# A change to a kernel

A Trainium2 kernel in raw Bass for eight cores. Each change is traced through the code before it is run; then its result is given, and at the end why.

## The inputs

From the reference program:

~~~python
D_MODEL = 1024
BATCH = 8
SEQ = 2048
DEPTH = 1
DEC_BATCH = 128
DEC_SEQ = 8
PAST_LEN = 16384
RET_HEADS = 4
RET_DK = 128
RET_DV = 128
RET_QK_W = RET_HEADS * RET_DK
RET_V_W = RET_HEADS * RET_DV
RET_CHUNK = 128
ROPE_BASE = 10000.0
SSM_W = D_MODEL // 2
SSM_GROUP = 16
SSM_GROUPS = SSM_W // SSM_GROUP
SSM_STATE = 64
DT_MIN = 1e-3
DT_MAX = 1e-1
D_FF = 4 * D_MODEL
N_BRANCH = 2
EPS = 1e-6
IN_SPLITS = (RET_QK_W, 2 * RET_QK_W, 2 * RET_QK_W + RET_V_W, 2 * RET_QK_W + 2 * RET_V_W,
             2 * RET_QK_W + 2 * RET_V_W + SSM_W, 2 * RET_QK_W + 2 * RET_V_W + SSM_W + D_MODEL)
IN_COLS = 2 * RET_QK_W + 2 * RET_V_W + SSM_W + N_BRANCH * D_MODEL
def setup_inputs(seed: int = 0) -> dict:
    key = jax.random.key(seed)
    ks = jax.random.split(key, 28)
    f32 = jnp.float32
    nrm = lambda k, shape, s: jax.random.normal(k, shape, f32) * s
    n_idx = jnp.arange(SSM_STATE, dtype=f32)
    lam_re = -0.5 + nrm(ks[10], (DEPTH, SSM_GROUPS, SSM_STATE), 0.01)
    lam_im = math.pi * n_idx[None, None, :] + nrm(ks[11], (DEPTH, SSM_GROUPS, SSM_STATE), 0.01)
    log_dt = jax.random.uniform(ks[12], (DEPTH, SSM_GROUPS), f32, math.log(DT_MIN), math.log(DT_MAX))
    return {
        'x_prompt': nrm(ks[0], (BATCH, SEQ, D_MODEL), 1.0),
        'x_sample': nrm(ks[1], (DEC_BATCH, DEC_SEQ, D_MODEL), 1.0),
        'c_prompt': nrm(ks[2], (BATCH, D_MODEL), 1.0),
        'c_sample': nrm(ks[3], (DEC_BATCH, D_MODEL), 1.0),
        'state_ret': nrm(ks[4], (DEPTH, DEC_BATCH, RET_HEADS, RET_DK, RET_DV), 1.0),
        'state_ssm_re': nrm(ks[5], (DEPTH, DEC_BATCH, SSM_GROUPS, SSM_STATE), 0.5),
        'state_ssm_im': nrm(ks[6], (DEPTH, DEC_BATCH, SSM_GROUPS, SSM_STATE), 0.5),
        'w_ada': nrm(ks[7], (DEPTH, D_MODEL, 6 * D_MODEL), D_MODEL ** -0.5),
        'b_ada': nrm(ks[8], (DEPTH, 6 * D_MODEL), 0.02),
        'norm1_g': 1.0 + nrm(ks[9], (DEPTH, D_MODEL), 0.02),
        'norm2_g': 1.0 + nrm(ks[13], (DEPTH, D_MODEL), 0.02),
        'w_in': nrm(ks[14], (DEPTH, D_MODEL, IN_COLS), D_MODEL ** -0.5),
        'ssm_lambda_re': lam_re,
        'ssm_lambda_im': lam_im,
        'ssm_log_dt': log_dt,
        'ssm_b_re': nrm(ks[15], (DEPTH, SSM_GROUPS, SSM_STATE, SSM_GROUP), (2 * SSM_GROUP) ** -0.5),
        'ssm_b_im': nrm(ks[16], (DEPTH, SSM_GROUPS, SSM_STATE, SSM_GROUP), (2 * SSM_GROUP) ** -0.5),
        'ssm_c_re': nrm(ks[17], (DEPTH, SSM_GROUPS, SSM_GROUP, SSM_STATE), (2 * SSM_STATE) ** -0.5),
        'ssm_c_im': nrm(ks[18], (DEPTH, SSM_GROUPS, SSM_GROUP, SSM_STATE), (2 * SSM_STATE) ** -0.5),
        'ssm_d': nrm(ks[19], (DEPTH, SSM_GROUPS, SSM_GROUP), 1.0),
        'w_glu': nrm(ks[20], (DEPTH, SSM_W, SSM_W), SSM_W ** -0.5),
        'w_br': nrm(ks[21], (DEPTH, RET_V_W, D_MODEL), RET_V_W ** -0.5),
        'w_bs': nrm(ks[22], (DEPTH, SSM_W, D_MODEL), SSM_W ** -0.5),
        'w_out': nrm(ks[23], (DEPTH, D_MODEL, D_MODEL), D_MODEL ** -0.5),
        'w_up': nrm(ks[24], (DEPTH, D_MODEL, D_FF), D_MODEL ** -0.5),
        'w_down': nrm(ks[25], (DEPTH, D_FF, D_MODEL), D_FF ** -0.5),
        'norm_f_g': 1.0 + nrm(ks[26], (D_MODEL,), 0.02),
    }
~~~

## The kernel

This version passes the check below. Parts that the changes do not touch are left out, as marked.

~~~python
import math
from contextlib import ExitStack
import numpy as np
import concourse.bass as bass
import concourse.mybir as mybir
from concourse.bass_utils import run_bass_kernel_spmd
F32 = mybir.dt.float32
BF16 = mybir.dt.bfloat16
I32 = mybir.dt.int32
AF = mybir.ActivationFunctionType
ALU = mybir.AluOpType
MUL, ADD, SUB = ALU.mult, ALU.add, ALU.subtract
# ... lines 13 to 17 left out
NT = 17
PD = 8
# ... lines 20 to 64 left out
    for T in range(NT):
# ... lines 66 to 93 left out
def build_program(cd):
# ... lines 95 to 138 left out
    with es:
        def sem(name):
            return es.enter_context(nc.semaphore(name))
        PS = es.enter_context(nc.psum_tensor("PS", [128, 4096], F32))
# ... lines 143 to 157 left out
        SL = AR.alloc([2, 16], F32)
        L8 = AR.alloc([3, 16], F32)
        seqp = AR.alloc([16], F32)
        ct0 = AR.alloc([2, 8], F32)
        ct1 = AR.alloc([2, 8], F32)
# ... lines 163 to 191 left out
        rpow = AR.alloc([16, 64], F32)
# ... lines 193 to 202 left out
        Dsb = AR.alloc([2, 512], F32)
        H = AR.alloc([2, 512], F32)
        X = AR.alloc([2, 512], F32)
# ... lines 206 to 238 left out
        cr = AR.alloc([8, 128], BF16)
        msf = [AR.alloc([4, 128], F32) for _ in range(2)]
        mrg2 = [AR.alloc([8, 128], BF16) for _ in range(2)]
# ... lines 242 to 321 left out
        m_evB = sem("m_evB")
        m_A2 = sem("m_A2")
        d_gtb = sem("d_gtb")
        d_gts = [sem("d_gts%d" % i) for i in range(2)]
# ... lines 326 to 332 left out
        t_Kd = sem("t_Kd")
        t_Ka = sem("t_Ka")
# ... lines 335 to 345 left out
        n_hT = sem("n_hT")
# ... lines 347 to 349 left out
        d_wU = sem("d_wU")
# ... lines 351 to 370 left out
        r_retf = sem("r_retf")
        r_brt = sem("r_brt")
        r_retT = sem("r_retT")
        d_rts = [sem("d_rts%d" % i) for i in range(2)]
# ... lines 375 to 383 left out
        s_a = sem("s_a")
        s_X = sem("s_X")
        s_b = sem("s_b")
        s_car = sem("s_car")
        s_Q = sem("s_Q")
        s_Y = sem("s_Y")
        s_Z = sem("s_Z")
        s_f = sem("s_f")
        s_y = sem("s_y")
        s_gl = sem("s_gl")
# ... lines 394 to 423 left out
        p_cr = sem("p_cr")
        p_bs = sem("p_bs")
        p_ms = sem("p_ms")
        p_mrg = sem("p_mrg")
        p_out = sem("p_out")
        p_ba = sem("p_ba")
# ... lines 430 to 433 left out
        d_wdn = [d_wQK, d_wVG, d_wU, d_wG]
# ... lines 435 to 450 left out
        N_LDT, N_ANG, N_PW, N_WALL, N_CL = 2, 12, 34, 77, 89
# ... lines 452 to 458 stand in the diff
            return s_begun(it - 2)
# ... lines 460 to 468 left out
        def pe_program(e):
# ... lines 470 to 483 left out
            def front_1(T):
                if T == 0:
                    e.wait_ge(c_ident, 2)
                if T >= 1:
                    e.wait_ge(n_hT, T)
# ... lines 489 to 491 left out
            def qk_1(T):
                hT = hT2[T % 2]
                e.wait_ge(n_hT, T + 1)
                e.wait_ge(d_wQK, 16)
                for j in range(2):
# ... lines 497 to 500 left out
                    if s_begun(T - 1) is not None:
                        e.wait_ge(s_Dc, 2 * s_begun(T - 1) + 1 + j)
                        e.wait_ge(s_a, 2 * s_begun(T - 1) + 1 + j)
# ... lines 504 to 508 left out
            def vg_1(T):
                hT = hT2[T % 2]
                e.wait_ge(d_wVG, 16)
                for j in range(2):
                    if T >= 1:
                        if j == 0:
# ... lines 515 to 523 stand in the diff
                        e.wait_ge(e_gl, 1 + j)
# ... lines 525 to 527 left out
            def u_1(T):
                hT = hT2[T % 2]
                e.wait_ge(d_wU, 16)
# ... lines 531 to 540 left out
            def qkT_1(T):
                e.wait_ge(r_qr, 2 * T + 2)
                e.wait_ge(r_Rf, prompts_before(T))
                if T == PD + 1:
                    e.wait_ge(r_retf, PD + 1)
# ... lines 546 to 551 left out
            def retT_1(T, b):
                e.wait_ge(r_retf, T + 1)
# ... lines 554 to 560 left out
            def scores_1(T):
                e.wait_ge(r_qkT, T + 1)
                e.wait_ge(n_hT, min(T + 3, NT))
# ... lines 564 to 566 left out
            def ret_1(T):
                vb = vb_of(T)
                i = prompts_before(T)
                e.wait_ge(r_Pm, T + 1)
# ... lines 571 to 578 stand in the diff
                    if i >= 1:
# ... lines 580 to 607 left out
                ins.then_inc(r_bo, 1)
# ... lines 609 to 616 stand in the diff
                    for k in range(8):
                        ins = e.matmul(bank(7)[0:17, :], lhsT=cTb[:, k, :], rhs=w[:, k, :], start=k == 0, stop=k == 7)
                else:
                    for mi in range(4):
                        for k in range(8):
                            ins = e.matmul(bank(7)[:, mi * 17:(mi + 1) * 17], lhsT=w[:, k, mi * 128:(mi + 1) * 128], rhs=cTb[:, k, :], start=k == 0, stop=k == 7)
                ins.then_inc(m_mmB, 1)
            def tables_wst(part):
                e.wait_ge(t_dve, N_WALL)
                e.wait_ge(c_ident, 2)
                for gq in range(2):
                    e.wait_ge(r_rt, 2 * (part + 2) - 1 + gq)
                    for gi in range(8):
# ... lines 630 to 636 stand in the diff
                    e.wait_ge(r_vb, T + 1)
                else:
                    e.wait_ge(r_gs, T + 1)
                for gi in range(4):
                    g = kq * 4 + gi
                    hs = slice(64 * (g // 16), 64 * (g // 16) + 64)
                    gl = g % 16
                    o = bank(b)[0:16, gi * 128:(gi + 1) * 128]
                    e.matmul(o[:, 0:112], lhsT=EB[hs, 0, gl, :], rhs=Cl[hs, 0, gl, 1:8, :].rearrange("p l m -> p (l m)"), start=True, stop=False)
                    e.matmul(o[:, 0:112], lhsT=EB[hs, 1, gl, :], rhs=Cl[hs, 1, gl, 1:8, :].rearrange("p l m -> p (l m)"), start=False, stop=True)
                    e.matmul(o[:, 112:128], lhsT=EB[hs, 0, gl, :], rhs=Cr[hs, gl, :], start=True, stop=False)
                    ins = e.matmul(o[:, 112:128], lhsT=EB[hs, 1, gl, :], rhs=Cni[hs, gl, :], start=False, stop=True)
                ins.then_inc(t_K, 1)
            def state_S5(s, b):
                u, hf = s // 2, s % 2
                e.wait_ge(d_U8[hf], 16 * (u + 1))
                if s == 0:
                    e.wait_ge(t_wstc, 4)
                for part in range(2):
                    for gi in range(8):
                        gl = hf * 8 + gi
                        for gh in range(2):
                            hs = slice(64 * gh, 64 * gh + 64)
                            ins = e.matmul(bank(b + part)[hs, gi * 64:(gi + 1) * 64], lhsT=Wst[:, part, gl, hs], rhs=U8[hf][:, gh, gi, :], start=True, stop=True)
                    ins.then_inc(s_D, 1)
            def out_S5(s, b):
                hf = s % 2
                e.wait_ge(s_f, 5 * (s + 1))
                e.wait_ge(t_Tp, 4)
                e.wait_ge(t_CL, 2)
                H2 = ((0, slice(0, 64)), (1, slice(64, 128)))
                for gi in range(8):
                    gl = hf * 8 + gi
                    o = [bank(b + gh)[:, gi * 64:(gi + 1) * 64] for gh in range(2)]
                    for gh, hs in H2:
                        e.matmul(o[gh], lhsT=Toep[:, gh * 16 + gl, :], rhs=U8[hf][:, gh, gi, :], start=True, stop=False)
                    for gh, hs in H2:
                        e.matmul(o[gh], lhsT=CL[hs, 0, gl, :], rhs=Sprev[hs, 0, gi, :], start=False, stop=False)
                    for gh, hs in H2:
                        ins = e.matmul(o[gh], lhsT=CL[hs, 1, gl, :], rhs=Sprev[hs, 1, gi, :], start=False, stop=True)
                        if gi == 7:
                            ins.then_inc(s_y, 1)
# ... lines 679 to 688 left out
            def out_S5d():
# ... lines 690 to 692 left out
                H2 = ((0, slice(0, 64)), (1, slice(64, 128)))
# ... lines 694 to 710 left out
            for T in range(NT):
                if T + 1 < NT:
                    front_1(T + 1)
# ... lines 714 to 721 stand in the diff
                        e.wait_ge(p_tgl, T - 13)
# ... lines 723 to 729 left out
                if T >= 1:
# ... lines 731 to 739 stand in the diff
                    state_S5(s_begun(T), 0)
                if s_ended(T) is not None:
                    e.wait_ge(r_vb, T + 1)
                    e.wait_ge(r_gs, T + 1)
                    out_S5(s_ended(T), 2)
# ... lines 745 to 750 left out
            def gate_r(T):
# ... lines 752 to 754 left out
                for hh in range(2):
                    if T >= 1:
                        e.wait_ge(p_ms, 2 * (T - 1) + 1 + hh)
                    else:
                        e.wait_ge(r_rt, 2 * NT - 1 + hh)
                        if s_begun(16) is not None:
                            e.wait_ge(s_Dc, 2 * s_begun(16) + 1 + hh)
                            e.wait_ge(s_a, 2 * s_begun(16) + 1 + hh)
# ... lines 763 to 767 left out
            def gate_s(T):
                hT = hT2[(T + 1) % 2]
                for hh in range(2):
                    if T >= 1:
                        e.wait_ge(p_ts, 2 * (T - 1) + 1 + hh)
                    else:
                        e.wait_ge(r_vb, NT)
                        e.wait_ge(r_gs, NT)
                    if T >= 1 and s_begun(16 + T) is not None:
                        e.wait_ge(s_Dc, 2 * s_begun(16 + T) + 1 + hh)
                        e.wait_ge(s_a, 2 * s_begun(16 + T) + 1 + hh)
                    for mi in range(4):
# ... lines 780 to 782 left out
                    ins.then_inc(p_gs, 1)
# ... lines 784 to 791 stand in the diff
            def out_2(T):
                if T >= 1:
                    e.wait_ge(p_ba, T)
# ... lines 795 to 800 stand in the diff
                    for k in range(8):
                        ins = e.matmul(bank(6 + hf), lhsT=mrg2[T % 2][:, k, :], rhs=wout[:, k, hf * 512:(hf + 1) * 512], start=k == 0, stop=k == 7)
                ins.then_inc(p_out, 1)
            def branch_r(T):
                e.wait_ge(d_rtl[T % 2], 16 * (T // 2 + 1))
                e.wait_ge(d_wbr, 16)
                for hh in range(2):
                    if T >= 2 and hh == 0:
                        e.wait_ge(n_hT, NT + T - 1)
                    if hh == 1 and glu_of(17 + T)[0] is not None:
# ... lines 811 to 814 left out
                    if T == 0:
                        if hh == 0:
                            e.wait_ge(r_Rf, NT - 1)
                        else:
# ... lines 819 to 826 stand in the diff
                        m = hh * 4 + mi
# ... lines 828 to 830 left out
            def branch_s(T):
                u, j = unit_of(T)
                e.wait_ge(d_wbs, 16)
                if u is None:
                    e.wait_ge(p_ssmg, 9)
                    cb = (0, 1, 2, 3)
                    rhs = [ssmgd[:, c, :] for c in range(4)]
                else:
                    e.wait_ge(p_ssmg, n_glu(u, 3) + 1)
                    cb = CB
                    rhs = [ssmg[u % 2][:, c, :].rearrange("p (t n) -> p t n", t=8)[:, :, j * 16:(j + 1) * 16] for c in range(4)]
                for hh in range(2):
                    e.wait_ge(p_tr, 2 * T + 1 + hh)
                    for mi in range(4):
                        m = hh * 4 + mi
                        for kc in range(4):
                            ins = e.matmul(bank(hh)[:, mi * 128:(mi + 1) * 128], lhsT=wbs[:, cb[kc], m * 128:(m + 1) * 128], rhs=rhs[kc], start=kc == 0, stop=kc == 3)
                    ins.then_inc(p_bs, 1)
# ... lines 849 to 854 left out
            for T in range(NT):
                it = NT + T
                gate_r(T)
                if T == 0:
                    qkT_1(16)
# ... lines 860 to 874 stand in the diff
                        glu(glu_of(it)[0], glu_of(it)[1], 5)
                if T >= 1:
                    out_2(T - 1)
                gate_s(T)
# ... lines 879 to 893 stand in the diff
                e.wait_ge(d_h2[T % 2], 16 * (T // 2 + 1))
                for f4 in range(8):
# ... lines 896 to 900 left out
                    else:
                        e.wait_ge(p_cr, 2 * NT)
# ... lines 903 to 910 left out
            def down_F(T):
                e.wait_ge(f_ga, T)
                e.wait_ge(f_hid, 8 * T + 8)
                for hf in range(2):
# ... lines 915 to 917 left out
            def down_F01():
                e.wait_ge(p_ba, NT)
                e.wait_ge(n_hT, 2 * NT)
# ... lines 921 to 951 left out
        def act_program(e):
# ... lines 953 to 1041 left out
            def gelu_S5(s, b):
                for gh in range(2):
                    e.wait_ge(s_y, 2 * s + 1 + gh)
                    if s >= 1:
                        e.wait_ge(d_yw, 16 * s)
                    e.activation(out=yg[:, gh, :], in_=bank(b + gh), func=AF.Gelu_apprx_tanh).then_inc(s_gl, 1)
# ... lines 1048 to 1062 left out
            for T in range(NT):
# ... lines 1064 to 1081 left out
                if T in (1, 2):
                    for gq in range(2):
# ... lines 1084 to 1091 stand in the diff
                if T == 4:
                    e.wait_ge(t_dve, N_CL)
                    e.wait_ge(t_pool, N_POOL)
# ... lines 1095 to 1101 stand in the diff
                        e.copy(out=Toep[:, g, :].rearrange("p g (m l) -> p g m l", l=8), in_=Ttmp[:, g, :].rearrange("p g (l m) -> p g m l", l=8)).then_inc(t_Tp, 1)
                if s_begun(T) is not None:
                    Dsb_S5(s_begun(T), 0)
                if s_ended(T) is not None:
                    gelu_S5(s_ended(T), 2)
# ... lines 1107 to 1115 left out
            def tr_2(T):
                for hh in range(2):
                    e.wait_ge(p_gr, 2 * T + 1 + hh)
                    if T >= 1:
                        e.wait_ge(p_cr, 2 * (T - 1) + 1 + hh)
# ... lines 1121 to 1123 left out
            def ts_2(T):
                for hh in range(2):
                    e.wait_ge(p_gs, 2 * T + 1 + hh)
                    if T >= 1:
                        e.wait_ge(p_ms, 2 * (T - 1) + 1 + hh)
# ... lines 1129 to 1134 left out
            for T in range(NT):
# ... lines 1136 to 1144 left out
                if T >= 1:
                    if it == IT_GLUD:
                        tgl_2(8, 5)
                    elif glu_of(it)[0] is not None:
# ... lines 1149 to 1153 left out
                    sq_2(T - 1)
# ... lines 1155 to 1161 stand in the diff
                for f4 in range(8):
# ... lines 1163 to 1169 left out
            def end_F(T):
# ... lines 1171 to 1173 left out
                else:
                    e.wait_ge(p_mrg, 2 * NT)
# ... lines 1176 to 1186 left out
        def dve_program(e):
# ... lines 1188 to 1191 left out
            steps = [0]
# ... lines 1193 to 1272 left out
            def state_weights(hf):
                p, w, t = prods(hf, PW, EB[:, 0], EB[:, 1])
                o = [Wall[:, c, 8 * hf:8 * hf + 8, :].rearrange("p g (m l) -> p g l m", l=8) for c in range(2)]
                tt_(t[0], w[0], p[0], MUL)
                tt_(t[1], w[1], p[1], MUL)
                tt_(o[0], t[0], t[1], SUB)
                tt_(t[0], w[0], p[1], MUL)
                tt_(t[1], w[1], p[0], MUL)
                tt_(o[1], t[0], t[1], ADD)
            def out_weights(hf):
                p, w, t = prods(hf, PWr, Cr, Ci)
                o = [Cl[:, c, 8 * hf:8 * hf + 8].rearrange("p g l m -> p (g l m)") for c in range(2)]
                tt_(t[0], w[0], p[0], MUL)
                tt_(t[1], w[1], p[1], MUL)
                tt_(o[0], tL[0], tL[1], SUB)
                tt_(t[0], w[0], p[1], MUL)
                tt_(t[1], w[1], p[0], MUL)
                stt_(o[1], tL[0], -1.0, tL[1], MUL, SUB)
# ... lines 1291 to 1303 left out
            def mod_B(j):
# ... lines 1305 to 1387 left out
            def retf_1(T):
                e.wait_ge(r_rs4, T + 1)
                e.wait_ge(r_gs, T + 1)
                b = 4 if T == PD else 7
                for h in range(4):
                    ins = e.scalar_tensor_tensor(out=retf[:, h, :], in0=bank(b)[:, h * 128:(h + 1) * 128], scalar=stat[:, 16 + h:17 + h], in1=gs2[T % 2][:, h * 128:(h + 1) * 128], op0=MUL, op1=MUL)
                ins.then_inc(r_retf, 1)
            def glv(t, hf):
                return t[:, 8 * hf:8 * hf + 8, :].rearrange("p g n -> p (g n)")
            def rot_S5(s, b):
                hf = s % 2
                for part in range(2):
                    e.wait_ge(s_Dc, 2 * s + 1 + part)
                    if s >= 1:
                        e.wait_ge(s_f, 5 * s)
# ... lines 1403 to 1436 stand in the diff
                e.tensor_tensor(out=H, in0=Dsb, in1=glv(cosT, hf).unsqueeze(1).to_broadcast([128, 2, 512]), op=MUL).then_inc(s_Z, 1)
            def state_S5(s):
                u, hf = s // 2, s % 2
                g = slice(8 * hf, 8 * hf + 8)
                H4 = H.rearrange("p c (g n) -> p c g n", g=8)
                X4 = X.rearrange("p c (g n) -> p c g n", g=8)
# ... lines 1443 to 1446 left out
                if u == 0:
                    e.memset(Sprev[:, :, :, 0], 0.0).then_inc(s_f, 1)
                else:
                    e.wait_ge(s_f, 5 * (s - 1))
                    e.tensor_copy(out=Sprev[:, :, :, 0], in_=SL[:, :, g]).then_inc(s_f, 1)
                e.wait_ge(s_Z, s + 1)
                e.wait_ge(s_Y, 2 * s + 2)
                for part, op in ((0, SUB), (1, ADD)):
                    e.tensor_tensor(out=Sprev[:, part, :, 1:64], in0=H4[:, part, :, 0:63], in1=X4[:, part, :, 0:63], op=op).then_inc(s_f, 1)
                e.wait_ge(s_f, 5 * s + 3)
                if u >= 1:
                    e.wait_ge(s_car, 5 * (s - 1))
                for part, op in ((0, SUB), (1, ADD)):
                    e.tensor_tensor(out=SL[:, part, g], in0=H4[:, part, :, 63], in1=X4[:, part, :, 63], op=op).then_inc(s_f, 1)
            def decode_S5(first):
                l8 = [L8[:, i, :].unsqueeze(2).to_broadcast([128, 16, 16]) for i in range(3)]
                if first:
                    e.wait_ge(d_SD, 16)
                    e.tensor_tensor(out=sd0, in0=SD, in1=L8[:, 0, :].unsqueeze(1).unsqueeze(3).to_broadcast([128, 2, 16, 16]), op=MUL).then_inc(e_st, 1)
# ... lines 1466 to 1481 left out
            front_ms(1)
# ... lines 1483 to 1490 stand in the diff
                    e.wait_ge(d_hTs[PD % 2], 16 * (PD // 2))
# ... lines 1492 to 1506 stand in the diff
                        e.wait_ge(d_ssd, 16)
# ... lines 1508 to 1518 left out
                gs_1(T)
# ... lines 1520 to 1531 stand in the diff
                        e.tensor_tensor(out=Kb[0:16, kq * 4:(kq + 1) * 4, 112:128], in0=src[:, :, 112:128], in1=dd, op=ADD).then_inc(t_Kd, 1)
# ... lines 1533 to 1536 left out
                if T >= 1:
                    retf_1(T - 1)
                if s_begun(T) is not None:
                    rot_S5(s_begun(T), 0)
                if s_begun(T - 1) is not None:
# ... lines 1542 to 1545 left out
            def battn_2(T):
                e.wait_ge(p_out, T + 1)
# ... lines 1548 to 1551 left out
                e.tensor_tensor(out=battn, in0=PS[:, 512 * 6:512 * 8], in1=gtD if T == PD else gtP, op=MUL).then_inc(p_ba, 1)
            def cr_2(T):
                for hh in range(2):
                    e.wait_ge(p_br, 2 * T + 1 + hh)
                    if T >= 1:
# ... lines 1557 to 1562 stand in the diff
                    e.wait_ge(p_ts, 2 * T + 1 + hh)
                    if T >= 1:
                        e.wait_ge(p_mrg, 2 * (T - 1) + 1 + hh)
                    else:
# ... lines 1567 to 1579 stand in the diff
                    e.wait_ge(d_h2s, 16 * PD)
                    e.wait_ge(p_mrg, 2 * T)
                    e.wait_ge(m_A2, 4)
                    hT_dec(NT + PD, 4, msf[0].rearrange("p a b -> p (a b)"), A2, sh2, h2T, 3)
# ... lines 1584 to 1590 stand in the diff
                    u, m = glu_of(it)
                    gate_glu(n_glu(u, m), ssm[:, m, :], ssmg[u % 2][:, m, :])
                if T == 0:
                    Pm_1(16)
# ... lines 1595 to 1612 stand in the diff
                    front_xn(NT + T - 1)
# ... lines 1614 to 1675 left out
        def pool_program(e):
# ... lines 1677 to 1681 left out
            steps = [0]
# ... lines 1683 to 1713 left out
            cast_load(e, wU, w_in, d_wU, 2048, 2560)
# ... lines 1715 to 1723 left out
            def load_adaB(j):
                c0 = (2048, 2560, 5120, 5632, 3072, 3584, 4096, 4608)[j]
                if j >= 2:
                    e.wait_ge(m_mmB, j - 1)
# ... lines 1728 to 1735 stand in the diff
                for j in range(2):
# ... lines 1737 to 1743 left out
            def rs4_1(T):
                e.wait_ge(r_ms4, T + 1)
                if T >= 1:
                    e.wait_ge(r_retf, T)
                e.tensor_tensor(out=stat[:, 16:20], in0=stat[:, 12:16], in1=nhalf, op=ALU.pow).then_inc(r_rs4, 1)
            def glv(t, hf):
                return t[:, 8 * hf:8 * hf + 8, :].rearrange("p g n -> p (g n)")
            def sin_S5(s):
                for part in range(2):
                    e.wait_ge(s_Dc, 2 * s + 2 - part)
                    if s >= 1:
                        e.wait_ge(s_f, 5 * s)
                    e.tensor_tensor(out=X[:, part, :], in0=Dsb[:, 1 - part, :], in1=glv(sinT, s % 2), op=MUL).then_inc(s_X, 1)
            def unsin_S5(s):
                e.wait_ge(s_b, 2 * s + 2)
                e.wait_ge(s_Q, 2 * s + 2)
                for part in range(2):
                    e.tensor_tensor(out=X[:, part, :], in0=Dsb[:, 1 - part, :], in1=glv(sinT, s % 2), op=MUL).then_inc(s_Y, 1)
            for T in range(NT):
# ... lines 1763 to 1780 stand in the diff
                    e.wait_ge(r_oT, 1)
                    e.wait_ge(d_gts[0], 32)
                    e.wait_ge(d_gts[1], 32)
# ... lines 1784 to 1794 left out
                if s_begun(T - 1) is not None:
                    unsin_S5(s_begun(T - 1))
                if s_begun(T) is not None:
                    sin_S5(s_begun(T))
            def x1_2(T):
                n = NT + T
                e.wait_ge(p_ba, T + 1)
# ... lines 1802 to 1839 left out
        def sp_program(e):
# ... lines 1841 to 1877 left out
            def load_U8(s):
                u, hf = s // 2, s % 2
                e.wait_ge(d_uw, 16 * (u + 1))
                if u >= 1:
                    e.wait_ge(s_y, 2 * (s - 2) + 2)
                else:
                    e.wait_ge(d_kd, 32)
                    e.wait_ge(t_CL, 2)
                    e.wait_ge(t_pool, N_POOL)
                src = uTd_[u].rearrange("(q g) p n -> q p g n", q=2)
                e.dma_start(out=U8[hf].rearrange("p h g n -> p (h g) n"), in_=src[hf]).then_inc(d_U8[hf], 16)
            def store_yg(s):
                u, hf = s // 2, s % 2
                e.wait_ge(s_gl, 2 * s + 2)
                dst = ysd[u].rearrange("(q g) p n -> q p g n", q=2)
                e.dma_start(out=dst[hf], in_=yg.rearrange("p h (g n) -> p (h g) n", g=8)).then_inc(d_yw, 16)
# ... lines 1894 to 1900 left out
            def tables():
                e.wait_ge(t_Kd, 8)
                e.wait_ge(t_Ka, 8)
# ... lines 1904 to 1906 left out
                e.dma_start(out=kdd[:, :, 128:240], in_=zero).then_inc(d_kd, 16)
# ... lines 1908 to 1915 stand in the diff
                e.wait_ge(d_uDw, 16)
                e.dma_start(out=U8d, in_=uDd.rearrange("g p n -> p g n")).then_inc(d_U8d, 16)
            def store_gt(j):
                if j < 2:
                    e.wait_ge(m_A2, j + 1)
                else:
                    e.wait_ge(m_evB, j + 1)
                e.dma_start(out=gtd[j // 2][:, (j % 2) * 512:(j % 2) * 512 + 512], in_=gts[j % 2][0:17]).then_inc(d_gts[j % 2], 16)
            def load_hT(T):
                n = NT + T
                if T < 2:
                    e.wait_ge(r_u, n - 1)
                else:
                    e.wait_ge(p_gs, 2 * (T - 1))
                e.wait_ge(d_hTs[T % 2], 16 * (T // 2 + 1))
                e.wait_ge(d_hTs[n % 2], 16 * ((NT - 1 - n % 2) // 2 + 1))
                e.dma_start(out=hT2[n % 2].rearrange("p a b -> p (a b)"), in_=hTd[T]).then_inc(d_hTl[n % 2], 16)
            def load_ret(T):
                e.wait_ge(d_rts[T % 2], 16 * (T // 2 + 1))
                if T >= 2:
                    e.wait_ge(p_br, 2 * (T - 1))
                else:
                    e.wait_ge(r_rt, 2 * NT - 2)
                e.dma_start(out=rtl[T % 2].rearrange("p a b -> p (a b)"), in_=retd[T]).then_inc(d_rtl[T % 2], 16)
# ... lines 1940 to 1943 left out
            def store_h2(T):
                e.wait_ge(n_hT, NT + T + 1)
# ... lines 1946 to 1967 stand in the diff
# ... lines 1968 to 1971 left out
# ... lines 1972 to 1982 stand in the diff
# ... lines 1983 to 1985 left out
                if s_ended(T) is not None:
                    store_yg(s_ended(T))
# ... lines 1988 to 1996 left out
            load_hT(1)
            e.wait_ge(r_rt, 2 * NT)
            e.wait_ge(d_gts[0], 32)
            e.wait_ge(d_gts[1], 32)
            load_gt(0, 0, gtP, d_gt1)
            for T in range(NT):
                it = NT + T
                if T >= 1 and T + 1 < NT:
# ... lines 2005 to 2010 stand in the diff
                    load_U8(6)
                if it == 18:
# ... lines 2013 to 2017 left out
                    e.wait_ge(d_rts[1], 16 * 8)
# ... lines 2019 to 2023 left out
                if it == 21:
                    load_U8(7)
# ... lines 2026 to 2031 left out
                if s_ended(it) is not None:
                    store_yg(s_ended(it))
                if it == 24:
                    e.wait_ge(s_f, 40)
                    e.dma_start(out=o_ssp, in_=SL.rearrange("p c g -> p (c g)")).then_inc(d_ssp, 16)
# ... lines 2037 to 2186 left out
~~~

## The check

Each version is built for the chip and then run in the instruction-level simulator with its race detector on. The run must end, and the outputs must be finite and agree with the reference within bounds. A version can fail by a data race, a semaphore race, a deadlock, NaN or inf, wrong values, a read of memory that it has not written, or a refusal by the build. The simulator fills memory that was never written with NaN and refuses most reads of bytes that still belong to an earlier tile. The race detector takes semaphore waits and drains, with what follows from them, as order. Queue order serves between TensorE's matmuls and transposes, except in the row-tile case below; on another engine it does not order a compute instruction's write after an earlier compute instruction's read, whatever the distance. It also counts as data races, when nothing orders them, two engines on one PSUM bank and 32-partition quadrant, reads included; two matmuls from different row tiles of one tiling mode into one bank and quadrant; and two Pool instructions in which different Q7 cores both read or both write the same 16 partitions, the cores being counted from each operand's start partition. A wait on an engine's compute instruction covers its earlier compute instructions. Most reads of SBUF or PSUM bytes last written under another tensor's name are refused, padding included.

## Change 1, to the kernel above

~~~diff
--- before.py
+++ after.py
@@ -452,7 +452,7 @@
         N_POOL = 4 + 5 * 11 + 2
         def cast_load(e, dst3, src2, s, c0=0, c1=None):
             e.dma_start(out=dst3, in_=src2.rearrange("(k p) c -> p k c", p=128)[:, :, c0:c1], max_dma_last_dim=10240).then_inc(s, 16)
-        S_IT = [6, 8, 11, 13, 16, 18, 20, 22]
+        S_IT = [7, 9, 12, 14, 16, 18, 20, 22]
         def s_begun(it):
             return S_IT.index(it) if it in S_IT else None
         def s_ended(it):
@@ -515,9 +515,9 @@
                             e.wait_ge(r_vb, T)
                         else:
                             e.wait_ge(r_gs, T)
-                    if 3 <= T <= 6:
-                        e.wait_ge(t_Kd, 2 * (T - 3) + 1 + j)
-                        e.wait_ge(t_Ka, 2 * (T - 3) + 1 + j)
+                    if 4 <= T <= 7:
+                        e.wait_ge(t_Kd, 2 * (T - 4) + 1 + j)
+                        e.wait_ge(t_Ka, 2 * (T - 4) + 1 + j)
                     if s_ended(T - 1) is not None:
                         e.wait_ge(s_gl, 2 * s_ended(T - 1) + 1 + j)
                     if T == PD + 5:
@@ -571,8 +571,8 @@
                 e.wait_ge(r_vb, T + 1)
                 if T >= 1:
                     e.wait_ge(r_retf, T)
-                if T < 8:
-                    e.wait_ge(m_evB, T + 1)
+                if 1 <= T < 9:
+                    e.wait_ge(m_evB, T)
                 if 12 <= T <= 15:
                     e.wait_ge(p_tgl, T - 11)
                 if T != PD:
@@ -609,8 +609,7 @@
             def mod_B(j):
                 if j >= 1:
                     e.wait_ge(m_evB, j)
-                if j >= 1:
-                    e.wait_ge(r_retf, j)
+                e.wait_ge(r_retf, j + 1)
                 e.wait_ge(d_adaB[j % 2], 16 * (j // 2 + 1))
                 w = adaB[j % 2]
                 if j < 4:
@@ -630,7 +629,7 @@
                         ins = e.transpose(out=bankbf(gq)[:, gi * 128:(gi + 1) * 128], in_=Wall[:, part, gq * 8 + gi, :], identity=identb)
                     ins.then_inc(t_wst, 1)
             def tables_K(kq):
-                T = kq // 2 + 2
+                T = kq // 2 + 3
                 b = 2 + kq % 2
                 e.wait_ge(t_dve, N_CL)
                 if kq % 2 == 0:
@@ -714,8 +713,8 @@
                 qk_1(T)
                 if T >= 1:
                     qkT_1(T - 1)
-                if 1 <= T <= 8:
-                    mod_B(T - 1)
+                if 2 <= T <= 9:
+                    mod_B(T - 2)
                 if 13 <= T <= 16:
                     e.wait_ge(r_retf, T - 1)
                     if T >= 14:
@@ -731,9 +730,9 @@
                     ret_1(T - 1)
                 if T in (1, 2):
                     tables_wst(T - 1)
-                if 2 <= T <= 5:
-                    tables_K(2 * T - 4)
-                    tables_K(2 * T - 3)
+                if 3 <= T <= 6:
+                    tables_K(2 * T - 6)
+                    tables_K(2 * T - 5)
                 if s_begun(T) is not None:
                     for j in range(2):
                         e.wait_ge(r_rt, 2 * T + 1 + j)
@@ -784,8 +783,6 @@
             def front_2(T, b):
                 if b == 4:
                     e.wait_ge(p_cr, 2 * (T + 1) + 2)
-                    if s_ended(16 + T + 2) is not None:
-                        e.wait_ge(s_gl, 2 * s_ended(16 + T + 2) + 1)
                 else:
                     e.wait_ge(p_ms, 2 * NT)
                 front(NT + T, b)
@@ -795,6 +792,8 @@
                 else:
                     e.wait_ge(r_retf, NT)
                     e.wait_ge(r_retT, NT - 1)
+                if s_ended(17 + T) is not None:
+                    e.wait_ge(s_gl, 2 * s_ended(17 + T) + 2)
                 e.wait_ge(p_mrg, 2 * T + 2)
                 e.wait_ge(d_wout, 16)
                 for hf in range(2):
@@ -819,8 +818,6 @@
                             e.wait_ge(r_Pm, NT)
                     if T >= 1:
                         e.wait_ge(p_cr, 2 * (T - 1) + 1 + hh)
-                    if s_ended(16 + T) is not None:
-                        e.wait_ge(s_gl, 2 * s_ended(16 + T) + 1 + hh)
                     if T == 1 and hh == 0:
                         e.wait_ge(r_retT, NT)
                     for mi in range(4):
@@ -860,15 +857,11 @@
                     retT_1(15, 6)
                 if T == 1:
                     e.wait_ge(p_cr, 1)
-                    if s_ended(17) is not None:
-                        e.wait_ge(s_gl, 2 * s_ended(17) + 1)
                     retT_1(16, 4)
                 if T >= 2:
                     front_2(T - 2, 4)
                 if T >= 1 and (glu_of(it)[0] is not None or it == IT_GLUD):
                     e.wait_ge(p_cr, 2 * T)
-                    if s_ended(it - 1) is not None:
-                        e.wait_ge(s_gl, 2 * s_ended(it - 1) + 2)
                     if it == IT_GLUD:
                         glu_dec()
                     else:
@@ -879,15 +872,15 @@
                 if T == 0:
                     scores_1(16)
                     ret_1(16)
+                branch_s(T)
                 branch_r(T)
-                branch_s(T)
                 if s_begun(it) is not None:
                     for hh in range(2):
                         e.wait_ge(p_ts, 2 * T + 1 + hh)
                     state_S5(s_begun(it), 2)
                 if s_ended(it) is not None:
-                    e.wait_ge(p_cr, 2 * T + 2)
-                    out_S5(s_ended(it), 4)
+                    e.wait_ge(p_ba, T)
+                    out_S5(s_ended(it), 6)
             out_2(16)
             front_2(15, 0)
             def up_F(T):
@@ -1084,8 +1077,8 @@
                         i = 2 * (T - 1) + gq
                         e.wait_ge(t_wst, i + 1)
                         e.copy(out=Wst[:, T - 1, gq * 8:(gq + 1) * 8, :].rearrange("p g q -> p (g q)"), in_=bankbf(gq)).then_inc(t_wstc, 1)
-                if 2 <= T <= 5:
-                    for kq in (2 * T - 4, 2 * T - 3):
+                if 3 <= T <= 6:
+                    for kq in (2 * T - 6, 2 * T - 5):
                         e.wait_ge(t_Kd, kq + 1)
                         src = bank(2 + kq % 2)[0:16, :].rearrange("p (g c) -> p g c", g=4)
                         e.copy(out=Kb[0:16, kq * 4:(kq + 1) * 4, 0:112], in_=src[:, :, 0:112]).then_inc(t_Ka, 1)
@@ -1095,7 +1088,7 @@
                     e.wait_ge(t_wst, 4)
                     for part in range(2):
                         e.copy(out=CL[:, part].rearrange("p g (m l) -> p g m l", l=8), in_=Cl[:, part].rearrange("p g l m -> p g m l")).then_inc(t_CL, 1)
-                if T == 7:
+                if T == 8:
                     e.wait_ge(d_toep, 128)
                     for i in range(4):
                         g = slice(8 * i, 8 * i + 8)
@@ -1155,7 +1148,7 @@
                 if s_begun(it) is not None:
                     Dsb_S5(s_begun(it), 2)
                 if s_ended(it) is not None:
-                    gelu_S5(s_ended(it), 4)
+                    gelu_S5(s_ended(it), 6)
             front2_hT(15, 0)
             sq_2(16)
             def up_F(T):
@@ -1403,34 +1396,35 @@
                     else:
                         e.wait_ge(t_pool, N_POOL)
                     e.tensor_tensor(out=H[:, part, :], in0=bank(b + part), in1=glv(cosT, hf), op=MUL).then_inc(s_a, 1)
-            def scan_S5(s, first):
+            def inputs_S5(s):
                 u, hf = s // 2, s % 2
                 H4 = H.rearrange("p c (g n) -> p c g n", g=8)
-                if first:
-                    for part, op in ((0, ADD), (1, SUB)):
-                        e.wait_ge(s_X, 2 * s + 1 + part)
-                        e.wait_ge(s_a, 2 * s + 1 + part)
-                        e.tensor_tensor(out=H[:, part, :], in0=H[:, part, :], in1=X[:, part, :], op=op).then_inc(s_b, 1)
+                for part, op in ((0, ADD), (1, SUB)):
+                    e.wait_ge(s_X, 2 * s + 1 + part)
+                    e.wait_ge(s_a, 2 * s + 1 + part)
+                    e.tensor_tensor(out=H[:, part, :], in0=H[:, part, :], in1=X[:, part, :], op=op).then_inc(s_b, 1)
+                if u >= 1:
+                    g = slice(8 * hf, 8 * hf + 8)
+                    n0 = 5 * (s - 2)
+                    e.wait_ge(s_f, 5 * (s - 1))
+                    if n0 >= 1:
+                        e.wait_ge(s_car, n0)
+                    e.tensor_tensor(out=ct0, in0=SL[:, :, g], in1=L8[:, 0, g].unsqueeze(1).to_broadcast([128, 2, 8]), op=MUL).then_inc(s_car, 1)
+                    e.tensor_tensor(out=ct1[:, 0, :], in0=SL[:, 1, g], in1=L8[:, 2, g], op=MUL).then_inc(s_car, 1)
+                    e.tensor_tensor(out=ct1[:, 1, :], in0=SL[:, 0, g], in1=L8[:, 1, g], op=MUL).then_inc(s_car, 1)
+                    e.wait_ge(s_car, n0 + 3)
+                    e.tensor_tensor(out=ct0, in0=ct0, in1=ct1, op=ADD).then_inc(s_car, 1)
+                    e.wait_ge(s_car, n0 + 4)
+                    e.wait_ge(s_b, 2 * s + 2)
+                    e.tensor_tensor(out=H4[:, :, :, 0], in0=H4[:, :, :, 0], in1=ct0, op=ADD).then_inc(s_car, 1)
+            def scan_S5(s):
+                u, hf = s // 2, s % 2
+                for part in range(2):
+                    e.wait_ge(s_b, 2 * s + 1 + part)
                     if u >= 1:
-                        g = slice(8 * hf, 8 * hf + 8)
-                        n0 = 5 * (s - 2)
-                        e.wait_ge(s_f, 5 * (s - 1))
-                        if n0 >= 1:
-                            e.wait_ge(s_car, n0)
-                        e.tensor_tensor(out=ct0, in0=SL[:, :, g], in1=L8[:, 0, g].unsqueeze(1).to_broadcast([128, 2, 8]), op=MUL).then_inc(s_car, 1)
-                        e.tensor_tensor(out=ct1[:, 0, :], in0=SL[:, 1, g], in1=L8[:, 2, g], op=MUL).then_inc(s_car, 1)
-                        e.tensor_tensor(out=ct1[:, 1, :], in0=SL[:, 0, g], in1=L8[:, 1, g], op=MUL).then_inc(s_car, 1)
-                        e.wait_ge(s_car, n0 + 3)
-                        e.tensor_tensor(out=ct0, in0=ct0, in1=ct1, op=ADD).then_inc(s_car, 1)
-                        e.wait_ge(s_car, n0 + 4)
-                        e.wait_ge(s_b, 2 * s + 2)
-                        e.tensor_tensor(out=H4[:, :, :, 0], in0=H4[:, :, :, 0], in1=ct0, op=ADD).then_inc(s_car, 1)
-                part = 0 if first else 1
-                e.wait_ge(s_b, 2 * s + 1 + part)
-                if u >= 1:
-                    e.wait_ge(s_car, 5 * (s - 1))
-                e.wait_ge(s_X, 2 * s + 2)
-                e.tensor_tensor_scan(out=Dsb[:, part, :], data0=glv(rpow, hf), data1=H[:, part, :], initial=0.0, op0=MUL, op1=ADD).then_inc(s_Q, 1)
+                        e.wait_ge(s_car, 5 * (s - 1))
+                    e.wait_ge(s_X, 2 * s + 2)
+                    e.tensor_tensor_scan(out=Dsb[:, part, :], data0=glv(rpow, hf), data1=H[:, part, :], initial=0.0, op0=MUL, op1=ADD).then_inc(s_Q, 1)
             def unrot_S5(s):
                 hf = s % 2
                 e.wait_ge(s_Q, 2 * s + 2)
@@ -1483,8 +1477,6 @@
             mod_A()
             front_xn(1)
             state_weights(0)
-            state_weights(1)
-            assert steps[0] == N_WALL, steps
             for T in range(NT):
                 if T + 1 == PD:
                     e.wait_ge(r_u, PD - 1)
@@ -1492,15 +1484,15 @@
                     e.wait_ge(t_CL, 2)
                     hT_dec(PD, 5, htmp, A1, sh1, hT2[PD % 2], 0)
                 rot_1(T)
-                if T in (0, 1):
-                    out_weights(T)
-                    assert steps[0] == N_CL - 6 + 6 * T, steps
+                if T == 0:
+                    state_weights(1)
+                    assert steps[0] == N_WALL, steps
                 if s_ended(T) is not None:
                     state_S5(s_ended(T))
                 if s_begun(T - 1) is not None:
-                    scan_S5(s_begun(T - 1), True)
-                if 1 <= T <= 8:
-                    mod_B(T - 1)
+                    inputs_S5(s_begun(T - 1))
+                if 2 <= T <= 9:
+                    mod_B(T - 2)
                 if 13 <= T <= 16:
                     m = T - 13
                     if m == 0:
@@ -1520,12 +1512,15 @@
                 if T + 2 < NT:
                     front_xn(T + 2)
                 if s_begun(T - 1) is not None:
-                    scan_S5(s_begun(T - 1), False)
+                    scan_S5(s_begun(T - 1))
                 if T >= 1 and T - 1 != PD:
                     Rup_1(T - 1)
-                if 2 <= T <= 5:
+                if T in (1, 2):
+                    out_weights(T - 1)
+                    assert steps[0] == N_CL - 12 + 6 * T, steps
+                if 3 <= T <= 6:
                     e.wait_ge(d_s5p, 48)
-                    for kq in (2 * T - 4, 2 * T - 3):
+                    for kq in (2 * T - 6, 2 * T - 5):
                         e.wait_ge(t_K, kq + 1)
                         src = bank(2 + kq % 2)[0:16, :].rearrange("p (g c) -> p g c", g=4)
                         dd = dI[0:16, kq * 64:(kq + 1) * 64].rearrange("p (g m) -> p g m", g=4)
@@ -1557,6 +1552,13 @@
                         e.wait_ge(p_mrg, 2 * (T - 1) + 1 + hh)
                     b = bank(4 + hh).rearrange("p (a b) -> p a b", a=4)
                     e.scalar_tensor_tensor(out=cr[:, hh * 4:(hh + 1) * 4, :], in0=trb[:, hh * 4:(hh + 1) * 4, :], scalar=1.0, in1=b, op0=ADD, op1=MUL).then_inc(p_cr, 1)
+                    e.wait_ge(p_ms, 2 * T + 1 + hh)
+                    e.wait_ge(p_cr, 2 * T + 1 + hh)
+                    if T >= 2:
+                        e.wait_ge(p_out, T - 1)
+                    if T == 1:
+                        e.wait_ge(d_rts[0], 16 * 9)
+                    e.tensor_tensor(out=mrg2[T % 2][:, hh * 4:(hh + 1) * 4, :], in0=msf[hh], in1=cr[:, hh * 4:(hh + 1) * 4, :], op=ADD).then_inc(p_mrg, 1)
             def ms_2(T):
                 for hh in range(2):
                     e.wait_ge(p_bs, 2 * T + 1 + hh)
@@ -1567,13 +1569,6 @@
                         e.wait_ge(r_retf, NT)
                     b = bank(hh).rearrange("p (a b) -> p a b", a=4)
                     e.scalar_tensor_tensor(out=msf[hh], in0=tsb[:, hh * 4:(hh + 1) * 4, :], scalar=1.0, in1=b, op0=ADD, op1=MUL).then_inc(p_ms, 1)
-                    e.wait_ge(p_ms, 2 * T + 1 + hh)
-                    e.wait_ge(p_cr, 2 * T + 1 + hh)
-                    if T >= 2:
-                        e.wait_ge(p_out, T - 1)
-                    if T == 1:
-                        e.wait_ge(d_rts[0], 16 * 9)
-                    e.tensor_tensor(out=mrg2[T % 2][:, hh * 4:(hh + 1) * 4, :], in0=msf[hh], in1=cr[:, hh * 4:(hh + 1) * 4, :], op=ADD).then_inc(p_mrg, 1)
             for T in range(NT):
                 it = NT + T
                 if T == PD + 2:
@@ -1584,7 +1579,7 @@
                 if s_ended(it) is not None:
                     state_S5(s_ended(it))
                 if s_begun(it - 1) is not None:
-                    scan_S5(s_begun(it - 1), True)
+                    inputs_S5(s_begun(it - 1))
                 if it == IT_GLUD:
                     gate_glu(8, ssmd.rearrange("p a b -> p (a b)"), ssmgd.rearrange("p a b -> p (a b)"))
                 elif T >= 1 and glu_of(it)[0] is not None:
@@ -1595,18 +1590,17 @@
                 if T >= 1:
                     battn_2(T - 1)
                 if s_begun(it - 1) is not None:
-                    scan_S5(s_begun(it - 1), False)
+                    scan_S5(s_begun(it - 1))
                 if T == 0:
                     Rup_1(16)
                     ms4_1(16)
+                    retf_1(16)
+                ms_2(T)
                 cr_2(T)
                 if T >= 1:
                     front_ms(NT + T - 1)
                 if s_begun(it) is not None:
                     rot_S5(s_begun(it), 2)
-                if T == 0:
-                    retf_1(16)
-                ms_2(T)
                 if s_begun(it - 1) is not None:
                     unrot_S5(s_begun(it - 1))
                 if T >= 1:
@@ -1728,8 +1722,6 @@
                 else:
                     e.wait_ge(m_mmA, 4)
                 cast_load(e, adaB[j % 2], w_ada, d_adaB[j % 2], c0, c0 + 512)
-            load_adaB(0)
-            load_adaB(1)
             for k in (2, 4):
                 rot_table(k)
             def rot_1(T):
@@ -1763,18 +1755,24 @@
                 rot_1(T)
                 if T + 2 < NT:
                     front_rs(T + 2)
+                if T == 0:
+                    e.wait_ge(d_wU, 16)
+                    load_adaB(0)
+                    load_adaB(1)
                 if T in (0, 1, 2):
                     rot_table(8 << T)
                 if T == 3:
                     done(e.memset(rpow[:, :, 0:1], 0.0))
                     done(e.tensor_copy(out=rpow[:, :, 1:64], in_=tA[4].unsqueeze(2).to_broadcast([128, 16, 63])))
                     assert steps[0] == N_POOL, steps
-                if 1 <= T <= 6:
-                    load_adaB(T + 1)
-                if T == 6:
+                if 2 <= T <= 7:
+                    load_adaB(T)
+                if T == 7:
                     e.wait_ge(t_Kd, 8)
                     cast_load(e, wglu, w_glu, d_wglu)
                 if T == 6:
+                    e.wait_ge(d_gts[0], 32)
+                    e.wait_ge(d_gts[1], 32)
                     e.dma_start(out=R0b.rearrange("p b h e -> p (b h) e"), in_=sret.rearrange("b h d e -> d (b h) e")).then_inc(d_R0b, 16)
                 if T == PD + 2:
                     e.wait_ge(m_mmB, 8)
@@ -1908,8 +1906,10 @@
                 e.wait_ge(d_kd, 32)
                 e.wait_ge(t_CL, 2)
                 e.wait_ge(t_pool, N_POOL)
+                load_U8(0)
                 for a in range(8):
                     e.dma_start(out=Ttmp[a:128:8], in_=kdd[:, :, (7 - a) * 16:(7 - a) * 16 + 128]).then_inc(d_toep, 16)
+                load_U8(1)
             def decode_u():
                 e.wait_ge(r_uT, PD + 1)
                 e.dma_start(out=uDd.rearrange("g q n -> (g q n)").rearrange("(c p x) -> p c x", c=4, p=128), in_=uTd).then_inc(d_uDw, 16)
@@ -1946,22 +1946,27 @@
                 e.dma_start(out=h2d[T], in_=h2T.rearrange("p a b -> p (a b)")).then_inc(d_h2s, 16)
             store_hT(0)
             for T in range(NT):
+                if T == 16:
+                    load_hT(0)
                 if T + 3 < NT + 2:
                     load_x(T + 3)
+                if T == 16:
+                    load_ret(0)
+                    load_ret(1)
                 if T + 1 < NT:
                     store_hT(T + 1)
                 if T + 2 < NT:
                     load_rot(T + 2)
                 if T >= 2:
                     store_ret(T - 2)
-                if 1 <= T <= 4:
-                    store_gt(T - 1)
-                if T == 5:
+                if 2 <= T <= 5:
+                    store_gt(T - 2)
+                if T == 6:
                     tables()
-                for s, t in ((0, 5), (1, 6), (2, 9), (3, 11), (4, 14), (5, 16)):
+                for s, t in ((2, 10), (3, 12), (4, 15)):
                     if T == t:
                         load_U8(s)
-                if T == PD:
+                if T == PD + 1:
                     e.wait_ge(t_Tp, 4)
                     e.dma_start(out=SD.rearrange("p c g b -> p (c g b)"), in_=sssm).then_inc(d_SD, 16)
                 if T == PD + 1:
@@ -1972,11 +1977,7 @@
                 if T == PD + 1:
                     e.wait_ge(r_Pm, PD + 1)
                     load_mask(0)
-                if T == 16:
-                    load_hT(0)
-                    load_ret(0)
-                    load_ret(1)
-                if T == 11:
+                if T == 12:
                     load_ssm(0)
                     e.wait_ge(e_st, 5)
                     e.dma_start(out=o_ssd, in_=sd0.rearrange("p c g b -> p (c g b)")).then_inc(d_ssd, 16)
@@ -2005,6 +2006,7 @@
                     load_hT(T + 1)
                     load_ret(T + 1)
                 if it == 17:
+                    load_U8(5)
                     store_ret(15)
                     load_ssm(1)
                 if it == 19:
~~~

### Trace

1. The hunks, in order.
   - `S_IT` becomes 7, 9, 12, 14, 16, 18, 20, 22.
   - `vg_1` shifts its `t_Kd`/`t_Ka` waits to T=4..7.
   - `ret_1` waits `m_evB, T` for T=1..8. `mod_B` waits `r_retf, j + 1` and runs at T=2..9.
   - `tables_K` moves to T=3..6 on PE, ACT and DVE.
   - `front_2`, `branch_r`, `retT_1(16,4)` and the glu site lose their `s_gl` waits. `out_2` gains one. Phase-2 `out_S5`/`gelu_S5` move from bank 4 to bank 6.
   - `branch_s` goes before `branch_r`. DVE runs `ms_2` before `cr_2`, and the merge moves into `cr_2`.
   - The `Toep` copies move to ACT T=8.
   - `scan_S5` is split into `inputs_S5` and `scan_S5`. `state_weights(1)` moves into the loop, and `out_weights` shifts to T=1 and 2.
   - `load_adaB` and `wglu` shift on Pool, and `R0b` gains `d_gts` waits.
   - SP moves `load_hT(0)`, `load_ret`, `store_gt`, `tables`, `load_U8`, `SD` and `load_ssm(0)`.

2. Schedule. The printed `return s_begun(it - 2)` gives the end times 9, 11, 14, 16, 18, 20, 22, 24. Under the old list they were 8, 10, 13, 15, 18, 20, 22, 24. So `s_ended(16)`, formerly None, is now 3, and `s_ended(15)` is now None. Each site that covers an end at the last phase-1 trip therefore needs a look (step 7).

3. mod_B, first trip. PE T=2 runs `mod_B(0)` after `r_retf` 1, which DVE gives in `retf_1(0)` at T=1. DVE runs `mod_B(0)` at T=2, and `ret_1(1)` then waits `m_evB` 1. The last trip is T=9: `mod_B(7)` waits `r_retf` 8 (`retf_1(7)`, DVE T=8), and `ret_1(8)` waits `m_evB` 8. Pool's `load_adaB(2)` at T=2 waits `m_mmB` 1, which comes from that same PE trip. Does Pool stall in a cycle? Pool T=1 is complete by then, and `mod_B(0)` needs only `r_retf` 1 and the loads made at Pool T=0. No cycle shows here.

4. Tables. `out_weights(0)` and `out_weights(1)` run at DVE T=1 and 2. The assert `N_CL - 12 + 6 * T` gives 83 and 89, the second equal to `N_CL`, and `state_weights(1)` ends at `N_WALL` = 77 before them. `tables_K` kq 0,1 runs at PE T=3 and kq 6,7 at T=6. `vg_1(4)` waits `t_Kd` and `t_Ka` for 1 and 2, `vg_1(7)` for 7 and 8, so banks 2 and 3 are drained. `tables()` at SP T=6 wants `t_Kd` 8, which DVE supplies at T=6. `Toep` is copied at ACT T=8, and the first `out_S5`, at T=9, waits `t_Tp` 4.

5. U8. `load_U8(2)` at SP T=10 waits `s_y` 2, from `out_S5(0)` at PE T=9. `load_U8(3)` at T=12 waits 4 (T=11). `load_U8(4)` at T=15 waits 6 (T=14). `load_U8(5)` at it=17 waits 8, from `out_S5(3)` at T=16, ahead of `state_S5(5)` at it=18. Each producer precedes its consumer.

6. Phase-2 banks 6 and 7. `out_S5` at trip T waits `p_ba, T`, so `battn_2(T-1)` has read both banks. `out_2(T)`, issued one trip later, waits `s_gl` to `2 * s_ended(17 + T) + 2`, which covers `gelu_S5` of both banks. The removed `s_gl` waits at `branch_r`, `front_2`, `retT_1(16,4)` and the glu site guarded banks 4 and 5, which phase-2 gelu no longer reads. For T=0 the old `branch_r` test on `s_ended(16)` would also have concerned banks 4 and 5. Swapping the branches keeps `p_ms` before the merge: `ms_2(T)` is now issued first on DVE, and the merge waits `p_ms` and `p_cr`. These close by quoted waits.

7. Phase-1 end 3, at T=16. PE runs `out_S5(s_ended(T), 2)`, which writes banks 2 and 3. ACT runs `gelu_S5(3, 2)`, which reads `bank(b + gh)`, banks 2 and 3, raising `s_gl` to 7 and then 8. Inside phase 1 the next writer of these banks is `vg_1(T+1)`, guarded by `s_gl, 2 * s_ended(T - 1) + 1 + j`. There is no `vg_1(17)`. Which access writes those banks next?
   Phase-2 `state_S5(s, 2)` first waits `p_ts`, and `gate_s` waits `s_Dc`/`s_a` of the state begun one trip earlier. So `gate_s` uses banks 2 and 3. The lines for T=0 are `e.wait_ge(r_vb, NT)` and `e.wait_ge(r_gs, NT)`, and the next condition requires `T >= 1`. No `s_gl` wait stands there, and the matmuls follow.

8. Does another wait put gelu(3) before `gate_s(0)`?
   - `r_vb` 17 and `r_gs` 17 were already required by `out_S5(3)` itself, so they precede the gelu.
   - `gate_r(0)` waits `r_rt` and `s_Dc`/`s_a` for `s_begun(16)` = 4. On ACT, `Dsb_S5(s_begun(T), 0)` is issued before `gelu_S5` in that trip, so its count says nothing about the gelu. `s_a` comes from DVE's `rot_S5`, which has no `s_gl` wait.
   - `qkT_1(16)` waits `r_qr` and `r_Rf`. `retT_1(15, 6)` waits `r_retf`. These are upstream of the gelu in the printed code.
   - `p_tr`, which ACT gives after the gelu, is waited on only in `branch_s`, after `gate_s`. `scores_1(16)`, with its `r_qkT` wait, also comes after `gate_s`.
   - SP's `store_yg(3)` waits `s_gl` 8, but `load_hT(0)`, which feeds `hT2[1]` for `gate_r(0)` and `gate_s(0)`, is now issued at the start of SP T=16, before that store.
   Lines 745 to 750 and 752 to 754 are left out. The printed waits give no edge.

9. Consequence. The PE write of `gate_s(0)` and the ACT read of `gelu_S5(3)` touch the same banks and partitions without order. The Trainium skill's PSUM page says that two engines on one bank and quadrant must be kept apart by semaphores, since the hardware does not arbitrate. PE queue order covers only the write after `out_S5`, not the ACT read.

10. Remaining places. `load_hT(0)` at SP T=16 waits `d_hTs[1]` 128: the odd stores 1..15 make eight, all issued by then. `R0b` gains `d_gts` waits that SP meets at T=5. In `inputs_S5` the carry is added to `H` after `s_b` 2s+2, and both scans wait `s_car`. No deadlock or bad operand shows in the printed lines.

11. Weighing. One fault stands. Moving the end of section 3 from it=15 to it=16 puts it at the phase border, where `gate_s(0)` has no guard for banks 2 and 3. It lacks an order on any schedule and would be met at the start of phase 2. The forecast is a data race in PSUM, with some doubt from the unseen lines around `gate_r`.

Verdict before the run: it fails with a data race (chance of passing: 14 in 100).

### Result

The version failed with a data race.

~~~text
PsumBankConflict: PSUM bank conflict (core 0): PE WRITE(PS) and the earlier Activation READ(PS) both use PSUM bank 2, partitions 0-31, and nothing orders them: the earlier instruction is Activation instruction #354 and engine PE is only synchronized with Activation instructions through #353.
Prior Instruction I-14242 : ACT Activation out=[dt.bfloat16@arena_set+76288:[[105728, 128], [1, 512]]] in=[dt.float32@PS_set+1024:[[4096, 128], [1, 512]], 0, 1, 0] func=ActivationFunctionType.Gelu_apprx_tanh  update:S[s_gl]++1
Current Instruction I-3367 :  PE Matmult out=[dt.float32@PS_set+1024:[[4096, 128], [1, 128]]] in=[dt.bfloat16@arena_set+87040:[[105728, 128], [1, 128]], dt.bfloat16@arena_set+24064:[[105728, 128], [1, 128]]] start_tensor_calc=True stop_tensor_calc=False tile_size=(128, 128) tile_position=(0, 0) 
~~~

## Trying a fix

Step 7 found this fault and step 8 looked in vain for an order. ACT #354 is the `bank(2)` half of `gelu_S5(3, 2)`; the PE Matmult at `PS_set+1024` fits `gate_s(0)`. Its T=0 arm needs `s_gl` 7 and 8, one per bank.

~~~diff
--- before.py
+++ after.py
@@ -773,4 +773,6 @@
                         e.wait_ge(r_vb, NT)
                         e.wait_ge(r_gs, NT)
+                        if s_ended(16) is not None:
+                            e.wait_ge(s_gl, 2 * s_ended(16) + 1 + hh)
                     if T >= 1 and s_begun(16 + T) is not None:
                         e.wait_ge(s_Dc, 2 * s_begun(16 + T) + 1 + hh)
~~~

The new waits ask for 7 before bank 2 and 8 before bank 3, so each gelu read ends before the matmuls write. The gelu needs `s_y` 7 and 8 from `out_S5(3, 2)`, issued earlier on PE, and `d_yw` 48 from an earlier store, so no cycle shows. The risk is a second fault further into phase 2, in the reordered branches or the move to banks 6 and 7, whose aliases are partly left out. Chance of passing: 66 in 100.

The patched version failed with a data race.

~~~text
RaceCondition: Single-core race (core 0)
WRITE(arena) without proper synchronization with prior op READ(arena) which is DVE instruction #674, but this WRITE is only synchronized with DVE instructions through #673.
Prior Instruction I-16842 : DVE TensorTensor out=[dt.bfloat16@arena_set+91648:[[105728, 128], [1, 512]]] in=[dt.float32@arena_set+48640:[[52864, 128], [1, 512]], dt.float32@arena_set+741:[[52864, 128], [17, 4], [0, 8], [1, 16]]] op=AluOpType.add  update:S[n_hT]++1
[cut]
~~~

### A second try, on top of the first

The run shows the first conflict gone and a race it hid. DVE #674 adds a shift, reads 512 fp32 values and raises `n_hT`. This fits the last add of `hT_dec(NT + PD, ...)` at T=10, with `msf[0]` as scratch. The write is cut from the message; `ms_2(10)`, hh=0, is the likely one. Formerly `cr_2(10)` came first and waited `p_br` 21, from `branch_r(10)`, which had waited `n_hT` for `NT + T - 1` = 26, this add's count. Change 1 put `branch_s` and `ms_2` first, so `p_bs` 21 precedes that wait, and DVE queue order does not order the write after the read. The repair must order this add before `msf[0]` is rewritten, and a wait for count 26 does that. A wait in `ms_2` keeps the swap; `msf[1]` is not that scratch.

~~~diff
--- before.py
+++ after.py
@@ -1563,4 +1563,6 @@
                     e.tensor_tensor(out=mrg2[T % 2][:, hh * 4:(hh + 1) * 4, :], in0=msf[hh], in1=cr[:, hh * 4:(hh + 1) * 4, :], op=ADD).then_inc(p_mrg, 1)
             def ms_2(T):
+                if T == PD + 2:
+                    e.wait_ge(n_hT, NT + PD + 1)
                 for hh in range(2):
                     e.wait_ge(p_bs, 2 * T + 1 + hh)
~~~

`n_hT` 26 comes from the add that DVE issued earlier in the same trip, so the wait orders the `msf[0]` write and cannot block on later work. `branch_r(10)` and `store_h2(8)` already use that count. The next increment, 27, should follow the transposes of PE trip 11, hence after the counted ones. The risk is another order that the swap removed through `p_br`, or a late fault in trips 10 to 16 or the tail. Chance of passing: 77 in 100.

The patched version passed the check.

The runs show that the first wait alone removed the PSUM report, and that with the second wait added the check passes. The second wait was not tested without the first, and the patched version was not run on a chip. The waits keep the new schedule, the branch swap included. The cut message does not name the write, but a wait at the head of `ms_2(10)` removed the second report, which fits the write to `msf[0]` there. That count 26 is this add's own, and 27 follows the transposes of trip 11, rested partly on left-out lines.

## Why change 1 failed

Two of the checker's rules decide this: two engines on one PSUM bank and quadrant need an order, and on DVE queue order does not put a write after an earlier read.

In the passing kernel section 3 ended at 15, so `vg_1(16)` waited for its gelu. The scratch was protected by way of PE, because `ms_2` stood behind a wait on `branch_r`. This second fault is one under the checker's rule for two accesses of one engine; nothing shown says that a chip would meet it.

A chip is exposed to the first fault too (not run): the Trainium skill's PSUM page reports `PSUM_COLLISION` and wrong reads when such accesses overlap, and a PE write that lands first destroys gelu's input.

The trace in hindsight. Steps 7 and 8 decided the first failure: no `vg_1(17)`, and no `s_gl` wait before `gate_s(0)`. Step 7 took banks 2 and 3 by inference over left-out lines; the message confirms bank 2.

Step 6, "These close by quoted waits", is false for the branch swap, and so is step 11's "One fault stands". Step 6 checked `p_ms` and `p_cr` for the merge, but not which earlier reads of `msf` the old `p_br` wait had also ordered. The second run showed that fault, and the patched version passes with its wait in `ms_2`. Step 8's upstream claim for `r_qr` and `r_Rf` rested on left-out lines, and no printed wait puts `r_retf` 16 before the gelu either; what the verdict needed was only that none of them waits for the gelu.

To carry over. When a pipeline section's end moves to the last trip of a phase, look up which access of the next phase writes its PSUM banks first, and check that some wait, direct or through another engine, orders it after the reader, since the old guard sat in a loop that has ended. When two blocks are swapped, also list what each old wait ordered through another engine.
